# Two-layer network: forgetting attention, spatial gating unit, squared-ReLU MLPs

A Trainium2 kernel in Tile, and a series of changes to it. Each change is traced through the code, then its result is given.

The kernel runs 256 tokens through an attention layer with forget gates, a squared-ReLU MLP, a spatial gating layer and a second MLP, with the residual in `x_res`. All weight matrices but `fox_f` and `sgu_ws` pass as halves of 1024 columns, one per entry of `self.steps`: a half is loaded by the sync queue into one of four `w_stage` slots, or taken from a quad tile in SBUF, then split by ScalarE into `w_hi` and by VectorE into `w_lo`. TensorE multiplies the parts into PSUM banks, and most MLP chunks use seven products on sums of blocks and weight quads in place of eight. `run` walks the steps in order, issues the splits three and four steps ahead, and calls the callbacks that `at` stored for each step. Tile orders the engines by the tiles that each instruction reads and writes, and the pool called `mix` is closed and opened again between attention, MLP and gating.

## The inputs

The reference program's inputs, by name, type and shape:

~~~text
x: float32 [1, 256, 2048]
g_mix: float32 [2, 2048]
g_mlp: float32 [2, 2048]
fox_w_in: float32 [1, 2048, 6160]
fox_b_f: float32 [1, 16]
fox_g_q: float32 [1, 128]
fox_g_k: float32 [1, 128]
fox_w_out: float32 [1, 2048, 2048]
sgu_w_in: float32 [1, 2048, 4096]
sgu_b_in: float32 [1, 4096]
sgu_g_v: float32 [1, 16, 128]
sgu_w_s: float32 [1, 16, 128, 128]
sgu_b_s: float32 [1, 16, 128]
sgu_w_out: float32 [1, 2048, 2048]
mlp_w1: float32 [2, 2048, 8192]
mlp_w2: float32 [2, 8192, 2048]
~~~

## The kernel

This version passes the check below.

~~~python
from contextlib import ExitStack
from itertools import chain, islice
import concourse.bass as bass
import concourse.tile as tile
from concourse import mybir
from concourse.masks import make_identity
F32 = mybir.dt.float32
F32R = mybir.dt.float32r
AF = mybir.ActivationFunctionType
ALU = mybir.AluOpType
AX = mybir.AxisListType
P = 128
D = 2048
S = 256
NT = S // P
KB = D // P
HEADS = 16
HD = D // HEADS
DFF = 4 * D
NSL = 512
GH = 4
EPS = 1e-6
NEG_INF = -1e30
C_GMIX0, C_GMLP0, C_GMIX1, C_GMLP1 = 0, 16, 32, 48
C_GQ, C_GK, C_GV, C_BU, C_BF = 64, 65, 66, 82, 98
N_PAR = 114
HALF = 1024
STAGE_BUFS = 4
SPLIT_BUFS = 4
SPLIT_AHEAD = 3
LOAD_AHEAD = SPLIT_AHEAD + STAGE_BUFS - 1
MC = 8
class Build:
    def __init__(self, tc, ins, out):
        self.tc, self.nc, self.ins, self.out = tc, tc.nc, ins, out
        self.halves = []
        self.steps = []
        self.sums = {}
        self.quads = {}
        self.tasks = {}
        self.split = {}
        self.staged = {}
    def load(self, i):
        if i >= len(self.halves) or i in self.staged or callable(self.halves[i]):
            return
        st = self.p_stage.tile([P, HALF], F32, name="w_stage")
        self.staged[i] = st
        src = self.halves[i]
        for sl in self.pieces(i):
            self.nc.sync.dma_start(out=st[:, sl], in_=src[:, sl])
    def sum_up(self, i):
        for fn in self.sums.get(i, ()):
            fn()
    def split_hi(self, i):
        if i >= len(self.halves):
            return
        if callable(self.halves[i]):
            self.staged[i] = self.halves[i]()
        hi = self.p_split.tile([P, HALF], F32R, name="w_hi", bufs=SPLIT_BUFS + 1)
        self.split[i] = [hi, None]
        for sl in self.pieces(i):
            self.nc.scalar.copy(out=hi[:, sl], in_=self.staged[i][:, sl])
    def split_lo(self, i):
        if i >= len(self.halves):
            return
        st, hi = self.staged[i], self.split[i][0]
        lo = self.split[i][1] = self.p_split.tile([P, HALF], F32R, name="w_lo")
        for sl in self.pieces(i):
            self.nc.vector.tensor_tensor(out=lo[:, sl], in0=st[:, sl], in1=hi[:, sl].bitcast(F32), op=ALU.subtract)
    def pieces(self, i):
        n = 2 if i < 2 else 1
        w = HALF // n
        return [slice(j * w, (j + 1) * w) for j in range(n)]
    def at(self, step, fn):
        self.tasks.setdefault(step, []).append(fn)
    def unit_x(self, chunks, opnd, done, by_token=False):
        nc = self.nc
        acc = []
        for c, src in enumerate(chunks):
            for h in range(2):
                i = len(self.halves)
                self.halves.append(src[:, h * HALF:(h + 1) * HALF])
                def work(i=i, k0=c * 4 + h * 2):
                    if not acc:
                        acc.extend(self.acc() for _ in range(NT))
                    hi, lo = self.split[i]
                    o = getattr(self, opnd)
                    order = [(k, t) for k in range(2) for t in range(NT)]
                    if by_token and k0 == KB - 2:
                        order.sort(key=lambda kt: kt[1])
                    for k, t in order:
                        kb = k0 + k
                        ws = slice(k * NSL, (k + 1) * NSL)
                        xh = o[:, kb, 0, t * P:(t + 1) * P]
                        xl = o[:, kb, 1, t * P:(t + 1) * P]
                        nc.tensor.matmul(out=acc[t], lhsT=xh, rhs=hi[:, ws], start=(kb == 0), stop=False)
                        nc.tensor.matmul(out=acc[t], lhsT=xh, rhs=lo[:, ws], start=False, stop=False)
                        nc.tensor.matmul(out=acc[t], lhsT=xl, rhs=hi[:, ws], start=False, stop=(kb == KB - 1))
                self.steps.append(work)
        last = len(self.steps) - 1
        self.at(last, lambda: done(acc, last))
        return last
    def mm_w(self, i, acc, kb, opnd):
        nc = self.nc
        hi, lo = self.split[i]
        o = getattr(self, opnd)
        ws = slice((kb % 8) * P, (kb % 8 + 1) * P)
        nc.tensor.matmul(out=acc, lhsT=hi[:, ws], rhs=o[:, kb, :, :].rearrange("p a s -> p (a s)"),
                         start=(kb == 0), stop=False)
        nc.tensor.matmul(out=acc[:, 0:S], lhsT=lo[:, ws], rhs=o[:, kb, 0, :], start=False, stop=(kb == KB - 1))
    def chunk_w(self, src, opnd, done):
        i = len(self.halves)
        self.halves += [src[:, 0:HALF], src[:, HALF:]]
        acc = []
        for h in range(2):
            def work(h=h):
                if not acc:
                    acc.append(self.acc())
                for kb in range(8 * h, 8 * h + 8):
                    self.mm_w(i + h, acc[0], kb, opnd)
            self.steps.append(work)
        last = len(self.steps) - 1
        self.at(last, lambda: done(acc[0], last))
        return last
    def acc(self):
        return self.p_acc.tile([P, NSL], F32, name="acc")
    def aux(self):
        return self.p_aux.tile([P, NSL], F32, name="aux")
    def rsqrt(self, ss, n, inv, name):
        nc = self.nc
        v = self.small.tile([P, n], F32, name=name + "_v")
        r = self.small.tile([P, n], F32, name=name)
        nc.vector.tensor_scalar(out=v, in0=ss, scalar1=inv, scalar2=EPS, op0=ALU.mult, op1=ALU.add)
        nc.gpsimd.tensor_tensor(out=r, in0=v, in1=self.mhalf[:, 0:n], op=ALU.pow)
        return r
    def square_sum(self, ss, t, n):
        junk = self.tmp.tile([P, 2, S], F32, name="m_a").rearrange("p a s -> p (a s)")
        self.nc.scalar.activation(out=junk, in_=self.x[:, t, n * NSL:(n + 1) * NSL], func=AF.Square,
                                  accum_out=ss[:, t, n:n + 1])
    def total_rsqrt(self, ss, key):
        tot = self.small.tile([P, NT], F32, name="tot_" + key)
        self.nc.vector.tensor_reduce(out=tot, in_=ss, axis=AX.X, op=ALU.add)
        self.r[key] = self.rsqrt(tot, NT, 1.0 / D, "r_" + key)
    def h_init(self, i):
        for k in (2 * i, 2 * i + 1):
            self.put_scaled(self.xT[:, k * S:(k + 1) * S], C_GMIX0, k)
    def put_scaled(self, src, gcol, kb):
        nc = self.nc
        g = self.par[:, gcol + kb:gcol + kb + 1]
        hi, lo = self.H[:, kb, 0, :], self.H[:, kb, 1, :]
        nc.scalar.activation(out=hi, in_=src, func=AF.Copy, scale=g)
        nc.vector.scalar_tensor_tensor(out=lo, in0=src, scalar=g, in1=hi.bitcast(F32), op0=ALU.mult, op1=ALU.subtract)
    def put_parts(self, src, hi, lo):
        nc = self.nc
        nc.scalar.copy(out=hi, in_=src)
        nc.vector.tensor_tensor(out=lo, in0=src, in1=hi.bitcast(F32), op=ALU.subtract)
    def residual(self, n, acc, scale, out=False):
        nc = self.nc
        for t in range(NT):
            w = NSL // 2 if out and n == 3 else NSL
            for a in range(0, NSL, w):
                c0 = n * NSL + a
                xs, part = self.x[:, t, c0:c0 + w], acc[t][:, a:a + w]
                if scale is None:
                    nc.vector.tensor_tensor(out=xs, in0=part, in1=xs, op=ALU.add)
                else:
                    nc.vector.scalar_tensor_tensor(out=xs, in0=part, scalar=scale[:, t:t + 1], in1=xs,
                                                   op0=ALU.mult, op1=ALU.add)
                if out:
                    nc.sync.dma_start(out=self.out[t * P:(t + 1) * P, c0:c0 + w], in_=xs)
    def next_norm(self, n, step, gcol, key):
        nc = self.nc
        if n == 0:
            self.ss[key] = self.small.tile([P, NT, 4], F32, name="ss_" + key)
        for t in range(NT):
            self.square_sum(self.ss[key], t, n)
        def transposes():
            for i in range(2):
                ps = self.aux()
                for j in range(2):
                    f0 = (4 * n + 2 * i + j) * P
                    for t in range(NT):
                        nc.tensor.transpose(out=ps[:, j * S + t * P:j * S + (t + 1) * P],
                                            in_=self.x[:, t, f0:f0 + P], identity=self.ident)
                for j in range(2):
                    self.put_scaled(ps[:, j * S:(j + 1) * S], gcol, 4 * n + 2 * i + j)
            if n == 3:
                self.total_rsqrt(self.ss[key], key)
        return transposes
    def fox(self):
        nc, ins = self.nc, self.ins
        last = {}
        for g in range(4):
            for w in range(3):
                u = g * 3 + w
                src = [ins["fox_in"][u * 4 + c] for c in range(4)]
                done = (lambda acc, step, g=g, w=w: self.fox_qk(g, w, acc, step)) if w < 2 else (
                    lambda acc, step, g=g: self.fox_v(g, acc, step))
                if u == 0:
                    last[g, w] = self.unit_x(src, "H", lambda acc, step, done=done: self.at(
                        step + 3, lambda: done(acc, step + 3)))
                else:
                    last[g, w] = self.unit_x(src, "H", done)
            s = last[g, 1] + (8 if g == 0 else 5)
            self.at(last[g, 1] + 3, self.fox_mask)
            self.at(s, lambda g=g: self.fox_scores(g, 0))
            self.at(s + 1, lambda g=g: self.fox_scores(g, 1))
            self.at(s + 1, lambda g=g: self.fox_softmax(g))
            self.at(s + 5, lambda g=g: self.fox_pT(g, 0))
            self.at(s + 6, lambda g=g: self.fox_pT(g, 1))
            self.at(s + 7, lambda g=g: self.fox_av(g, 0))
            self.at(s + 8, lambda g=g: self.fox_av(g, 1))
        self.at(2, self.x_norm)
        self.at(9, self.alloc_a)
        self.at(3, self.fox_f)
        self.at(12, self.fox_f_gate)
        self.at(14, self.fox_c)
    def alloc_a(self):
        self.A = self.p_a.tile([P, KB, 2, S], F32R, name="A")
    def x_norm(self):
        nc = self.nc
        ss = self.small.tile([P, NT, 4], F32, name="ss_mix0")
        for t in range(NT):
            nc.sync.dma_start(out=self.x[:, t, :], in_=self.ins["x"][:, t * D:(t + 1) * D])
        def stats():
            for t in range(NT):
                for n in range(4):
                    self.square_sum(ss, t, n)
            self.total_rsqrt(ss, "mix0")
        self.at(8, stats)
    def fox_f(self):
        nc = self.nc
        wf = self.att.tile([P, GH, S + P], F32, name="scores").rearrange("p h s -> p (h s)")
        wf = wf[:, 0:KB * HEADS].rearrange("p (k h) -> p k h", h=HEADS)
        nc.sync.dma_start(out=wf, in_=self.ins["fox_f"].rearrange("p (k h) -> p k h", h=HEADS))
        f = self.att.tile([P, KB, 2, HEADS], F32R, name="f_parts")
        sel = self.small.tile([2 * HEADS, HEADS], F32, name="sel")
        z = self.att.tile([P, GH, S + P], F32, name="probsT").rearrange("p h s -> p (h s)")[0:2 * HEADS, 0:2 * S]
        def parts():
            self.put_parts(wf, f[:, :, 0, :], f[:, :, 1, :])
            i = self.ident[0:2 * HEADS, :]
            nc.vector.tensor_tensor(out=sel, in0=i[:, 0:HEADS], in1=i[:, HEADS:2 * HEADS], op=ALU.add)
        def products():
            ps = self.aux()
            for kb in range(KB):
                nc.tensor.matmul(out=ps[0:2 * HEADS, :], lhsT=f[:, kb, :, :].rearrange("p a h -> p (a h)"),
                                 rhs=self.H[:, kb, :, :].rearrange("p a s -> p (a s)"),
                                 start=(kb == 0), stop=(kb == KB - 1))
            nc.scalar.copy(out=z, in_=ps[0:2 * HEADS, :])
        def by_token():
            ps = self.zf = self.aux()
            for t in range(NT):
                for a in range(2):
                    nc.tensor.matmul(out=ps[:, t * HEADS:(t + 1) * HEADS], lhsT=z[:, a * S + t * P:a * S + (t + 1) * P],
                                     rhs=sel, start=(a == 0), stop=(a == 1))
        self.at(self.now + 4, parts)
        self.at(self.now + 6, products)
        self.at(self.now + 8, by_token)
    def fox_f_gate(self):
        nc = self.nc
        n = NT * HEADS
        T = lambda name: self.small.tile([P, n], F32, name=name)
        z, az, e, u, d, l, r = (T("f_" + c) for c in "zaeudlr")
        r0 = self.r["mix0"]
        for t in range(NT):
            sl = slice(t * HEADS, (t + 1) * HEADS)
            nc.vector.scalar_tensor_tensor(out=z[:, sl], in0=self.zf[:, sl], scalar=r0[:, t:t + 1],
                                           in1=self.par[:, C_BF:C_BF + HEADS], op0=ALU.mult, op1=ALU.add)
        nc.vector.scalar_tensor_tensor(out=az, in0=z, scalar=-1.0, in1=z, op0=ALU.mult, op1=ALU.max)
        nc.scalar.activation(out=e, in_=az, func=AF.Exp, scale=-1.0)
        nc.vector.tensor_scalar(out=u, in0=e, scalar1=1.0, scalar2=None, op0=ALU.add)
        nc.scalar.activation(out=l, in_=u, func=AF.Ln)
        nc.vector.scalar_tensor_tensor(out=d, in0=u, scalar=-1.0, in1=e, op0=ALU.add, op1=ALU.subtract)
        nc.vector.reciprocal(out=r, in_=u)
        nc.vector.tensor_tensor(out=d, in0=d, in1=r, op=ALU.mult)
        nc.vector.tensor_tensor(out=l, in0=l, in1=d, op=ALU.subtract)
        logf = self.logf = T("logf")
        nc.vector.scalar_tensor_tensor(out=logf, in0=z, scalar=0.0, in1=l, op0=ALU.min, op1=ALU.subtract)
    def fox_c(self):
        nc = self.nc
        l0, l1 = self.logf[:, 0:HEADS], self.logf[:, HEADS:2 * HEADS]
        U, one = self.UO[:, 0:P], self.UO[:, P:2 * P]
        ps = self.aux()
        nc.tensor.matmul(out=ps[:, 0:HEADS], lhsT=U, rhs=l0, start=True, stop=True)
        nc.tensor.matmul(out=ps[:, HEADS:2 * HEADS], lhsT=one, rhs=l0, start=True, stop=False)
        nc.tensor.matmul(out=ps[:, HEADS:2 * HEADS], lhsT=U, rhs=l1, start=False, stop=True)
        self.c = self.small.tile([P, NT * HEADS], F32, name="c_tok")
        nc.vector.tensor_copy(out=self.c, in_=ps[:, 0:NT * HEADS])
        pt = self.aux()
        nc.tensor.matmul(out=pt[0:HEADS, 0:S], lhsT=l0, rhs=self.UO, start=True, stop=False)
        nc.tensor.matmul(out=pt[0:HEADS, P:S], lhsT=l1, rhs=U, start=False, stop=True)
        nct = self.att.tile([P, GH, P], F32, name="tt0").rearrange("p h s -> p (h s)")[0:HEADS, 0:S]
        nc.vector.tensor_scalar(out=nct, in0=pt[0:HEADS, 0:S], scalar1=-1.0, scalar2=None, op0=ALU.mult)
        nc.gpsimd.dma_start(out=self.c_dram, in_=nct)
    def fox_bias(self, g):
        nc = self.nc
        self.cb = self.att.tile([P, GH, S], F32, name="cb")
        rows = self.c_dram[g * GH:(g + 1) * GH, :].rearrange("h s -> (h s)").unsqueeze(0)
        nc.gpsimd.dma_start(out=self.cb.rearrange("p h s -> p (h s)"), in_=rows.broadcast_to([P, GH * S]))
    def fox_mask(self):
        nc, cb = self.nc, self.cb
        t0 = self.t0 = self.att.tile([P, GH, P], F32, name="tt0")
        tri = self.tri.unsqueeze(1).broadcast_to([P, GH, P])
        nc.gpsimd.tensor_tensor(out=t0, in0=cb[:, :, 0:P], in1=tri, op=ALU.add)
        nc.gpsimd.tensor_tensor(out=cb[:, :, P:S], in0=cb[:, :, P:S], in1=tri, op=ALU.add)
    def fox_qk(self, g, w, acc, step):
        nc = self.nc
        r0 = self.r["mix0"]
        nm = "qk"[w]
        q = self.att.tile([P, NT * GH, HD], F32, name="qk_nat")
        sq = self.att.tile([P, NT * GH, HD], F32, name="qk_sq")
        for t in range(NT):
            nc.scalar.activation(out=q[:, t * GH:(t + 1) * GH, :].rearrange("p h d -> p (h d)"), in_=acc[t],
                                 func=AF.Copy, scale=r0[:, t:t + 1])
        nc.vector.tensor_tensor(out=sq, in0=q, in1=q, op=ALU.mult)
        ss = self.small.tile([P, NT * GH], F32, name="ss_qk")
        nc.vector.tensor_reduce(out=ss, in_=sq, axis=AX.X, op=ALU.add)
        r = self.rsqrt(ss, NT * GH, 1.0 / HD, "r_qk")
        qT = self.att.tile([P, GH, S], F32, name=nm + "T")
        setattr(self, nm + "T", qT)
        def norm():
            nc.vector.tensor_tensor(out=sq, in0=q, in1=r.unsqueeze(2).broadcast_to([P, NT * GH, HD]), op=ALU.mult)
        def transposes():
            for hp in range(2):
                ps = self.aux()
                for j in range(2):
                    for t in range(NT):
                        nc.tensor.transpose(out=ps[:, j * S + t * P:j * S + (t + 1) * P],
                                            in_=sq[:, t * GH + 2 * hp + j, :], identity=self.ident)
                o = qT[:, 2 * hp:2 * hp + 2, :].rearrange("p h s -> p (h s)")
                if w == 0:
                    nc.scalar.activation(out=o, in_=ps, func=AF.Copy, scale=self.gq)
                else:
                    nc.vector.tensor_scalar(out=o, in0=ps, scalar1=self.par[:, C_GK:C_GK + 1], scalar2=None,
                                            op0=ALU.mult)
        self.at(step + 1, norm)
        self.at(step + 3, transposes)
        if w == 0:
            self.at(step + (5 if g == 0 else 4), lambda: self.fox_bias(g))
    def fox_v(self, g, acc, step):
        r0 = self.r["mix0"]
        self.v = self.att.tile([P, NT, GH * HD], F32, name="v_nat")
        for t in range(NT):
            self.nc.scalar.activation(out=self.v[:, t, :], in_=acc[t], func=AF.Copy, scale=r0[:, t:t + 1])
    def fox_scores(self, g, hp):
        nc = self.nc
        if hp == 0:
            self.s = self.att.tile([P, GH, S + P], F32, name="scores")
        p0, p1 = self.aux(), self.aux()
        for j in range(2):
            h = 2 * hp + j
            nc.tensor.matmul(out=p0[:, j * P:(j + 1) * P], lhsT=self.qT[:, h, 0:P], rhs=self.kT[:, h, 0:P],
                             start=True, stop=True)
            nc.tensor.matmul(out=p1[:, j * S:(j + 1) * S], lhsT=self.qT[:, h, P:S], rhs=self.kT[:, h, :],
                             start=True, stop=True)
        for j in range(2):
            h = 2 * hp + j
            c0 = self.c[:, g * GH + h:g * GH + h + 1]
            c1 = self.c[:, HEADS + g * GH + h:HEADS + g * GH + h + 1]
            nc.vector.scalar_tensor_tensor(out=self.s[:, h, 0:P], in0=p0[:, j * P:(j + 1) * P], scalar=c0,
                                           in1=self.t0[:, h, :], op0=ALU.add, op1=ALU.add)
            nc.vector.scalar_tensor_tensor(out=self.s[:, h, P:P + S], in0=p1[:, j * S:(j + 1) * S], scalar=c1,
                                           in1=self.cb[:, h, :], op0=ALU.add, op1=ALU.add)
    def fox_softmax(self, g):
        nc, s = self.nc, self.s
        parts = (slice(0, P), slice(P, P + S))
        nmax = self.small.tile([P, 2, GH], F32, name="nmax")
        den = self.small.tile([P, 2, GH], F32, name="den")
        rden = self.small.tile([P, 2, GH], F32, name="rden")
        for t, sl in enumerate(parts):
            nc.vector.tensor_reduce(out=nmax[:, t, :], in_=s[:, :, sl], axis=AX.X, op=ALU.max, negate=True)
            for h in range(GH):
                nc.scalar.activation(out=s[:, h, sl], in_=s[:, h, sl], func=AF.Exp, bias=nmax[:, t, h:h + 1],
                                     accum_out=den[:, t, h:h + 1])
        def norm():
            nc.vector.reciprocal(out=rden, in_=den)
            for t, sl in enumerate(parts):
                w = sl.stop - sl.start
                nc.vector.tensor_tensor(out=s[:, :, sl], in0=s[:, :, sl],
                                        in1=rden[:, t, :].unsqueeze(2).broadcast_to([P, GH, w]), op=ALU.mult)
        self.at(self.now + 2, norm)
    def fox_pT(self, g, hp):
        nc = self.nc
        if hp == 0:
            self.pT = self.att.tile([P, GH, S + P], F32, name="probsT")
        for h in (2 * hp, 2 * hp + 1):
            ps = self.aux()
            for b in range(3):
                nc.tensor.transpose(out=ps[:, b * P:(b + 1) * P], in_=self.s[:, h, b * P:(b + 1) * P],
                                    identity=self.ident)
            nc.scalar.copy(out=self.pT[:, h, :], in_=ps[:, 0:S + P])
    def fox_av(self, g, hp):
        nc = self.nc
        ps = self.aux()
        for j in range(2):
            h = 2 * hp + j
            nc.tensor.matmul(out=ps[:, j * S:(j + 1) * S], lhsT=self.v[:, 0, h * HD:(h + 1) * HD],
                             rhs=self.pT[:, h, 0:S], start=True, stop=False)
            nc.tensor.matmul(out=ps[:, j * S + P:(j + 1) * S], lhsT=self.v[:, 1, h * HD:(h + 1) * HD],
                             rhs=self.pT[:, h, S:S + P], start=False, stop=True)
        kb = g * GH + 2 * hp
        src = ps.rearrange("p (h s) -> p h s", s=S)
        self.put_parts(src, self.A[:, kb:kb + 2, 0, :], self.A[:, kb:kb + 2, 1, :])
    def out_proj(self, name, gcol, key):
        for n in range(4):
            def done(acc, step, n=n):
                self.residual(n, acc, None)
                tr = self.next_norm(n, step, gcol, key)
                self.at(step + (2 if n < 3 else 1), tr)
            self.unit_x([self.ins[name][n * 4 + c] for c in range(4)], "A", done)
    def pair_w3(self, srcs, done, late=False):
        nc = self.nc
        i = len(self.halves)
        acc = []
        index = {}
        def run(parts, new):
            for c, h in new:
                index[c, h] = len(self.halves)
                self.halves.append(srcs[c][:, h * HALF:(h + 1) * HALF])
            def work():
                if not acc:
                    if late:
                        acc.extend(self.acc()[:, 0:S] for _ in range(2))
                    else:
                        bank = self.acc()
                        acc.extend((bank[:, 0:S], bank[:, S:2 * S], bank))
                for c, a, b in parts:
                    for kb in range(a, b):
                        hi, lo = self.split[index[c, kb // 8]]
                        ws = slice((kb % 8) * P, (kb % 8 + 1) * P)
                        xh, xl = self.H[:, kb, 0, :], self.H[:, kb, 1, :]
                        nc.tensor.matmul(out=acc[c], lhsT=hi[:, ws], rhs=xh, start=(kb == 0), stop=False)
                        nc.tensor.matmul(out=acc[c], lhsT=hi[:, ws], rhs=xl, start=False, stop=False)
                        nc.tensor.matmul(out=acc[c], lhsT=lo[:, ws], rhs=xh, start=False, stop=(kb == KB - 1))
            self.steps.append(work)
        if late:
            run([(0, 0, 8)], [(0, 0)])
            yield
            run([(0, 8, 12), (1, 0, 4)], [(0, 1)])
            yield
            run([(1, 4, 12)], [(1, 0)])
            yield
            run([(0, 12, 16), (1, 12, 16)], [(1, 1)])
        else:
            for c in range(2):
                for h in range(2):
                    run([(c, 8 * h, 8 * h + 8)], [(c, h)])
                    if (c, h) != (1, 1):
                        yield
        self.at(len(self.steps) - 1, lambda: done(acc))
        yield
    def relu2(self, c, p):
        nc = self.nc
        rb2 = self.rb.unsqueeze(1).broadcast_to([P, 2, S])
        def done(acc):
            a = self.tmp.tile([P, 2, S], F32, name="m_a")
            if len(acc) == 3:
                nc.vector.scalar_tensor_tensor(out=a, in0=acc[2].rearrange("p (b s) -> p b s", s=S), scalar=0.0, in1=rb2,
                                               op0=ALU.max, op1=ALU.mult)
            else:
                for j in range(2):
                    nc.vector.scalar_tensor_tensor(out=a[:, j, :], in0=acc[j], scalar=0.0, in1=self.rb,
                                                   op0=ALU.max, op1=ALU.mult)
            nc.scalar.activation(out=a, in_=a, func=AF.Square)
            o = self.A[:, 8 * (c % 2):8 * (c % 2) + 8, :, :].rearrange("p (q k) a s -> p q k a s", q=2)[:, :, p, :, :]
            nc.scalar.copy(out=o[:, :, 0, :], in_=a)
            self.at(self.now + 1, lambda: self.quarters(c, p, a, o))
        return done
    def quarters(self, c, p, a, o):
        nc = self.nc
        nc.vector.tensor_tensor(out=o[:, :, 1, :], in0=a, in1=o[:, :, 0, :].bitcast(F32), op=ALU.subtract)
        s = self.sp.tile([P, 4, P], F32, name="sums")
        a11, a21, a12, a22 = a[:, 0, 0:P], a[:, 0, P:S], a[:, 1, 0:P], a[:, 1, P:S]
        nc.vector.tensor_tensor(out=s[:, 0], in0=a22, in1=a21, op=ALU.subtract)
        nc.vector.scalar_tensor_tensor(out=s[:, 1], in0=s[:, 0], scalar=-1.0, in1=a11, op0=ALU.mult, op1=ALU.subtract)
        nc.vector.tensor_tensor(out=s[:, 2], in0=a11, in1=a21, op=ALU.subtract)
        nc.vector.tensor_tensor(out=s[:, 3], in0=a12, in1=s[:, 1], op=ALU.add)
        d = self.SC[:, c % 2, p, :, :, :]
        nc.scalar.copy(out=d[:, :, 0, :], in_=s)
        self.at(self.now + 1, lambda: nc.vector.tensor_tensor(out=d[:, :, 1, :], in0=s, in1=d[:, :, 0, :].bitcast(F32),
                                                              op=ALU.subtract))
    def token_r(self, key):
        nc = self.nc
        r = self.r[key]
        dg = self.tmp.tile([P, 2, S], F32, name="m_a")[:, 0, :]
        for t in range(NT):
            nc.vector.tensor_scalar(out=dg[:, t * P:(t + 1) * P], in0=self.ident, scalar1=r[:, t:t + 1], scalar2=None,
                                    op0=ALU.mult)
        ps = self.aux()
        nc.tensor.matmul(out=ps[:, 0:S], lhsT=self.UO[:, P:2 * P], rhs=dg, start=True, stop=True)
        nc.scalar.copy(out=self.rb, in_=ps[:, 0:S])
    def add_x(self, t, n, bank, op=ALU.add, out=False):
        for a in range(0, NSL, NSL // 2 if out == 2 else NSL):
            w = NSL // 2 if out == 2 else NSL
            xs = self.x[:, t, n * NSL + a:n * NSL + a + w]
            self.nc.vector.tensor_tensor(out=xs, in0=xs, in1=bank[:, a:a + w], op=op)
            if out:
                self.nc.sync.dma_start(out=self.out[t * P:(t + 1) * P, n * NSL + a:n * NSL + a + w], in_=xs)
    def w2_quad(self, l, c, n, q):
        return self.ins["w2"][((l * MC + c) // 2 * 4 + n) * 4 + c % 2 * 2 + q]
    def sum_unit(self, l, c, u, out):
        nc = self.nc
        n0, n1 = 2 * u, 2 * u + 1
        bank, quad = {}, {}
        first, last = {}, {}
        def blk(q, t):
            def get(k):
                b = 8 * (c % 2) + 4 * q + k
                return self.A[:, b, 0, t * P:(t + 1) * P], self.A[:, b, 1, t * P:(t + 1) * P]
            return get
        def summed(n):
            return lambda k: (self.SC[:, c % 2, k, n, 0, :], self.SC[:, c % 2, k, n, 1, :])
        plan = (("p1", "Q", 0, "b11", blk(0, 0), ((0, n0, ALU.add),)),
                ("p3", "C12", 0, "b22", summed(3), ((0, n1, ALU.add),)),
                ("p2", "C11", 0, "b21", blk(1, 0), ((0, n0, ALU.add),)),
                ("p6", "Q", 1, "b22", summed(1), ((1, n0, ALU.add),)),
                ("p7", "R", 0, "b11", summed(2), ((1, n1, ALU.subtract),)),
                ("p5", "Q", 2, "b12", summed(0), ((0, n1, ALU.subtract), (1, n1, ALU.subtract))),
                ("p4", "R", 1, "b21", blk(1, 1), ((1, n0, ALU.add),)))
        ends = {(0, n0, "C11"): 1, (0, n1, "Q"): 1, (1, n0, "R"): 2, (1, n1, "Q"): 1}
        for name, bname, before, b, x, adds in plan:
            for j in range(2):
                i = len(self.halves)
                self.halves.append(lambda b=b, j=j: quad[b][:, j * HALF:(j + 1) * HALF])
                def work(i=i, j=j, bname=bname, before=before, x=x):
                    if bname not in bank:
                        bank[bname] = self.aux() if bname in "QR" else self.acc()
                    hi, lo = self.split[i]
                    for k in range(2):
                        xh, xl = x(2 * j + k)
                        ws = slice(k * NSL, (k + 1) * NSL)
                        for m, (s, w) in enumerate(((xh, hi), (xh, lo), (xl, hi))):
                            nc.tensor.matmul(out=bank[bname], lhsT=s, rhs=w[:, ws], start=(before == j == k == m == 0),
                                             stop=(j == k == 1 and m == 2), skip_group_check=True)
                self.steps.append(work)
                step = len(self.steps) - 1
                first.setdefault(name, step)
                last[name] = step
                if j == 1:
                    for t, n, op in adds:
                        self.at(step + 1, lambda t=t, n=n, op=op, bname=bname: self.add_x(
                            t, n, bank[bname], op, out and ends.get((t, n, bname), 0)))
                yield
        def load(b, n, q):
            t = quad[b] = self.sp.tile([P, 2 * HALF], F32, name=b)
            nc.sync.dma_start(out=t, in_=self.w2_quad(l, c, n, q))
        ahead = dict(b11=9, b22=9, b21=9, b12=13)
        for b, n, q, use, free in (("b11", n0, 0, "p1", "p7"), ("b22", n1, 1, "p3", "p6"), ("b21", n0, 1, "p2", "p4"),
                                   ("b12", n1, 0, "p2", "p5")):
            step = max(first[use] - SPLIT_AHEAD - ahead[b], self.free.get(b, 0), 0)
            self.quads.setdefault(step, []).append(lambda b=b, n=n, q=q: load(b, n, q))
            self.free[b] = last[free] - SPLIT_AHEAD + 1
            if b == "b12":
                self.quads.setdefault(step + 3, []).append(lambda: nc.gpsimd.dma_start(
                    out=quad["b12"], in_=self.w2_quad(l, c, n0, 0), accum_op=ALU.add))
        def sums(o, x, y, op):
            return lambda: nc.vector.tensor_tensor(out=quad[o], in0=quad[x], in1=quad[y], op=op)
        def dma_sum(o, x):
            return lambda: nc.gpsimd.dma_start(out=quad[o], in_=quad[x], accum_op=ALU.add)
        t2 = first["p6"] - 1
        self.sums.setdefault(t2, []).append(sums("b22", "b22", "b12", ALU.add))
        self.sums.setdefault(first["p7"] - 1, []).append(sums("b11", "b22", "b11", ALU.subtract))
        self.sums.setdefault(t2 + 2, []).append(dma_sum("b21", "b22"))
        assert t2 > last["p3"] and t2 + 1 > last["p2"] and first["p7"] - 1 > last["p1"]
    def plain_unit(self, l, c, u, out, ended):
        nc = self.nc
        for n in (2 * u, 2 * u + 1):
            acc = []
            for q in range(2):
                for h in range(2):
                    i = len(self.halves)
                    self.halves.append(self.w2_quad(l, c, n, q)[:, h * HALF:(h + 1) * HALF])
                    def work(i=i, q=q, h=h, acc=acc, n=n):
                        if not acc:
                            acc.extend(self.acc() for _ in range(NT))
                        hi, lo = self.split[i]
                        order = [(k, t) for k in range(2) for t in range(NT)]
                        for k, t in order:
                            b = 8 * (c % 2) + 4 * q + 2 * h + k
                            xh, xl = (self.A[:, b, a, t * P:(t + 1) * P] for a in range(2))
                            ws = slice(k * NSL, (k + 1) * NSL)
                            for m, (s, w) in enumerate(((xh, hi), (xh, lo), (xl, hi))):
                                nc.tensor.matmul(out=acc[t], lhsT=s, rhs=w[:, ws], start=(q == h == k == m == 0),
                                                 stop=(q == h == k == 1 and m == 2))
                    self.steps.append(work)
                    if (q, h) == (1, 1):
                        step = len(self.steps) - 1
                        def done(acc=acc, n=n, step=step):
                            for t in range(NT):
                                self.add_x(t, n, acc[t], out=out)
                            if ended:
                                ended(n, step)
                        self.at(step, done)
                    yield
    def first(self, l, c):
        for p in range(4):
            b = (l * MC + c) * 8 + p
            yield from self.pair_w3([self.ins["w1"][b], self.ins["w1"][b + 4]], self.relu2(c, p), late=c == p == 0)
    @staticmethod
    def merge(a, na, b, nb):
        i = j = 0
        while i < na or j < nb:
            if j >= nb or (i < na and i * nb <= j * na):
                next(a)
                i += 1
            else:
                next(b)
                j += 1
        for g in (a, b):
            assert next(g, None) is None
    def mlp(self, l, key, gcol, nkey):
        s0 = len(self.steps)
        self.free = dict.fromkeys(("b11", "b12", "b21", "b22"), s0 + 1)
        def begin():
            self.end_mix()
            self.sp = self.mix()
            self.SC = self.sp.tile([P, 2, 4, 4, 2, P], F32R, name="SC")
        self.at(s0, begin)
        self.at(s0 + 3, lambda: self.token_r(key))
        def ended(n, step):
            self.at(step + 2, self.next_norm(n, step, gcol, nkey))
        for _ in self.first(l, 0):
            pass
        for c in range(MC):
            if c < MC - 1:
                second = chain(self.sum_unit(l, c, 0, False), self.sum_unit(l, c, 1, False))
                self.merge(self.first(l, c + 1), 16, second, 28)
                continue
            out = nkey is None
            self.merge(self.plain_unit(l, c, 0, out, None if out else ended), 8, self.sum_unit(l, c, 1, out), 14)
            if not out:
                e = len(self.steps) - 1
                for n in range(2, 4):
                    self.at(e - 1 + n, lambda n=n, e=e: self.at(e + 1 + n, self.next_norm(n, 0, gcol, nkey)))
    def sgu(self):
        nc, ins = self.nc, self.ins
        s0 = len(self.steps)
        self.at(s0 + 1, self.sgu_load)
        for n in range(4):
            self.unit_x([ins["sgu_v"][n * 4 + c] for c in range(4)], "H",
                        lambda acc, step, n=n: self.sgu_v(n, acc, step))
        self.at(s0 + 14, lambda: self.token_r("mix1"))
        for kb in range(16):
            self.chunk_w(ins["sgu_u"][kb], "H", lambda acc, step, kb=kb: self.sgu_u(kb, acc, step))
        self.out_proj("sgu_out", C_GMLP1, "mlp1")
    def sgu_load(self):
        nc = self.nc
        self.end_mix()
        self.sg = self.mix()
        self.wsT = self.sg.tile([P, 16, P], F32, name="wsT")
        nc.sync.dma_start(out=self.wsT, in_=self.ins["sgu_ws"])
        self.mixT = self.sg.tile([P, 16, S], F32, name="mixT")
        self.at(self.now + 5, lambda: nc.vector.tensor_tensor(
            out=self.wsT, in0=self.wsT, in1=self.UO[:, 0:P].unsqueeze(1).broadcast_to([P, 16, P]), op=ALU.mult))
    def sgu_v(self, n, acc, step):
        nc = self.nc
        r = self.r["mix1"]
        bv = self.sg.tile([P, NSL], F32, name="bv")
        bs = self.sg.tile([P, 4, P], F32, name="bs")
        nc.scalar.dma_start(out=bv, in_=self.ins["sgu_bv"][n])
        nc.scalar.dma_start(out=bs, in_=self.ins["sgu_bs"][n])
        v = self.sg.tile([P, NT, 4, HD], F32, name="v_sg")
        sq = self.sg.tile([P, NT, 4, HD], F32, name="v_sq")
        for t in range(NT):
            vt = v[:, t].rearrange("p g d -> p (g d)")
            nc.vector.scalar_tensor_tensor(out=vt, in0=acc[t], scalar=r[:, t:t + 1], in1=bv, op0=ALU.mult,
                                           op1=ALU.add)
            nc.scalar.activation(out=vt, in_=vt, func=AF.Gelu_apprx_tanh)
        ss = self.small.tile([P, NT * 4], F32, name="ss_v")
        v8, sq8 = v.rearrange("p t g d -> p (t g) d"), sq.rearrange("p t g d -> p (t g) d")
        def norm1():
            nc.vector.tensor_tensor(out=sq8, in0=v8, in1=v8, op=ALU.mult)
            nc.vector.tensor_reduce(out=ss, in_=sq8, axis=AX.X, op=ALU.add)
            self.rv = self.rsqrt(ss, NT * 4, 1.0 / HD, "r_v")
        def norm2():
            nc.vector.tensor_tensor(out=sq8, in0=v8, in1=self.rv.unsqueeze(2).broadcast_to([P, NT * 4, HD]),
                                    op=ALU.mult)
        def mix():
            for gp in range(2):
                ps = self.aux()
                for j in range(2):
                    g = 2 * gp + j
                    for t in range(NT):
                        nc.tensor.matmul(out=ps[:, j * S + t * P:j * S + (t + 1) * P], lhsT=sq[:, t, g, :],
                                         rhs=self.wsT[:, 4 * n + g, :], start=True, stop=True)
                for j in range(2):
                    g = 2 * gp + j
                    gv = self.par[:, C_GV + 4 * n + g:C_GV + 4 * n + g + 1]
                    nc.vector.scalar_tensor_tensor(
                        out=self.mixT[:, 4 * n + g, :].rearrange("p (t s) -> p t s", t=NT),
                        in0=ps[:, j * S:(j + 1) * S].rearrange("p (t s) -> p t s", t=NT), scalar=gv,
                        in1=bs[:, g, :].unsqueeze(1).broadcast_to([P, NT, P]), op0=ALU.mult, op1=ALU.add)
        self.at(step + 1, norm1)
        self.at(step + 3, norm2)
        self.at(step + 5, mix)
    def sgu_u(self, kb, acc, step):
        nc = self.nc
        part = self.tmp.tile([P, 2, S], F32, name="m_a")[:, 0, :]
        a = self.sg.tile([P, S], F32, name="u_a", bufs=3)
        nc.scalar.copy(out=part, in_=acc[:, S:2 * S])
        nc.vector.tensor_tensor(out=a, in0=acc[:, 0:S], in1=part, op=ALU.add)
        nc.vector.tensor_tensor(out=a, in0=a, in1=self.rb, op=ALU.mult)
        def gelu():
            nc.scalar.activation(out=a, in_=a, func=AF.Gelu_apprx_tanh, bias=self.par[:, C_BU + kb:C_BU + kb + 1])
        def gate():
            nc.vector.tensor_tensor(out=a, in0=a, in1=self.mixT[:, kb, :], op=ALU.mult)
        def parts():
            self.put_parts(a, self.A[:, kb, 0, :], self.A[:, kb, 1, :])
        self.at(step + 1, gelu)
        self.at(step + 2, gate)
        self.at(step + 3, parts)
    def run(self):
        tc, nc, ins = self.tc, self.nc, self.ins
        with ExitStack() as ctx:
            pool = lambda name, bufs, **kw: ctx.enter_context(tc.tile_pool(name=name, bufs=bufs, **kw))
            const = pool("const", 1)
            self.p_stage = pool("stage", STAGE_BUFS)
            self.p_split = pool("split", SPLIT_BUFS)
            self.small = pool("small", 1)
            self.tmp = pool("tmp", 2)
            dram = pool("dram", 1, space=bass.MemoryType.DRAM)
            self.p_acc = pool("acc", 4, space=bass.MemoryType.PSUM)
            self.p_aux = pool("aux", 4, space=bass.MemoryType.PSUM)
            self.p_a = pool("a", 1)
            mix = ctx.enter_context(ExitStack())
            self.mix = lambda: mix.enter_context(tc.tile_pool(name="mix", bufs=1))
            self.end_mix = mix.close
            self.att = self.mix()
            self.ss, self.r = {}, {}
            self.H = const.tile([P, KB, 2, S], F32R, name="H")
            self.x = const.tile([P, NT, D], F32, name="x_res")
            self.par = const.tile([P, N_PAR], F32, name="par")
            self.c_dram = dram.tile([HEADS, S], F32, name="c_dram")
            self.ident = const.tile([P, P], F32, name="ident")
            self.tri = const.tile([P, P], F32, name="tri")
            self.UO = const.tile([P, 2 * P], F32, name="UO")
            self.mhalf = const.tile([P, 8], F32, name="mhalf")
            self.gq = const.tile([P, 1], F32, name="gq")
            self.rb = const.tile([P, S], F32, name="rb")
            self.fox()
            self.out_proj("fox_out", C_GMLP0, "mlp0")
            self.mlp(0, "mlp0", C_GMIX1, "mix1")
            self.sgu()
            self.mlp(1, "mlp1", None, None)
            staged = [i for i, src in enumerate(self.halves) if not callable(src)]
            self.loads = {}
            for m, i in enumerate(staged):
                if m >= LOAD_AHEAD:
                    self.loads.setdefault(staged[m - STAGE_BUFS] - SPLIT_AHEAD + 1, []).append(i)
            with tc.manual_schedule():
                nc.scalar.dma_start(out=self.par, in_=ins["par"])
                nc.vector.memset(self.UO, 1.0)
                nc.vector.memset(self.mhalf, -0.5)
                xT = self.xT = self.p_a.tile([P, 2 * KB * S], F32, name="A")
                for i in range(KB // 2):
                    sl = slice(2 * i * S, 2 * (i + 1) * S)
                    nc.sync.dma_start(out=xT[:, sl], in_=ins["xT"][:, sl])
                    if i < STAGE_BUFS:
                        self.load(i)
                nc.scalar.copy(out=self.gq, in_=self.mhalf[:, 0:1])
                warm = self.aux()
                for i in range(4):
                    nc.tensor.matmul(out=warm[:, 0:2 * P], lhsT=self.UO[:, 0:P], rhs=self.UO, start=True, stop=True)
                make_identity(nc, self.ident)
                nc.gpsimd.memset(self.tri, 0.0)
                nc.gpsimd.affine_select(out=self.tri, in_=self.tri, compare_op=ALU.is_ge, fill=NEG_INF, base=0,
                                        pattern=[[-1, P]], channel_multiplier=1)
                nc.gpsimd.affine_select(out=self.UO[:, 0:P], in_=self.UO[:, 0:P], compare_op=ALU.is_ge, fill=0.0,
                                        base=0, pattern=[[1, P]], channel_multiplier=-1)
                for i in range(STAGE_BUFS, LOAD_AHEAD):
                    self.load(i)
                for i in range(SPLIT_AHEAD):
                    self.h_init(i)
                    self.split_hi(i)
                    self.split_lo(i)
                nc.vector.tensor_scalar(out=self.gq, in0=self.par[:, C_GQ:C_GQ + 1], scalar1=float(HD) ** -0.5,
                                        scalar2=None, op0=ALU.mult)
                self.split_hi(SPLIT_AHEAD)
                i = 0
                while i < len(self.steps) or any(s >= i for s in self.tasks):
                    self.now = i
                    for fn in self.quads.get(i, ()):
                        fn()
                    for j in self.loads.get(i, ()):
                        self.load(j)
                    if i + SPLIT_AHEAD < KB // 2:
                        self.h_init(i + SPLIT_AHEAD)
                    self.split_lo(i + SPLIT_AHEAD)
                    self.sum_up(i + SPLIT_AHEAD + 1)
                    self.split_hi(i + SPLIT_AHEAD + 1)
                    if i < len(self.steps):
                        self.steps[i]()
                    for fn in self.tasks.get(i, ()):
                        fn()
                    i += 1
def _x_chunks(w):
    n = w.shape[1] // NSL
    v = w.reshape(4, 4, P, n, NSL).transpose(3, 0, 2, 1, 4)
    return v.reshape(n * 4, P, 4 * NSL)
def _w_chunks(w):
    n = w.shape[1] // P
    return w.reshape(KB, P, n, P).transpose(2, 1, 0, 3).reshape(n, P, KB * P)
def _lay_out(i):
    import numpy as np
    cols = lambda a: np.reshape(a, (-1, P)).T
    wi = i["fox_w_in"][0]
    qkv = wi[:, :3 * D].reshape(D, 3, 4, NSL).transpose(0, 2, 1, 3).reshape(D, 3 * D)
    sw, sb = i["sgu_w_in"][0], i["sgu_b_in"][0]
    par = [cols(i["g_mix"][0]), cols(i["g_mlp"][0]), cols(i["g_mix"][1]), cols(i["g_mlp"][1]),
           cols(i["fox_g_q"][0]), cols(i["fox_g_k"][0]), cols(i["sgu_g_v"][0]), cols(sb[:D]),
           np.broadcast_to(i["fox_b_f"][0], (P, HEADS))]
    x = i["x"][0]
    a = {
        "x": x.reshape(NT, P, D).transpose(1, 0, 2).reshape(P, NT * D),
        "xT": x.T.reshape(KB, P, S).transpose(1, 0, 2).reshape(P, KB * S),
        "par": np.concatenate(par, axis=1),
        "fox_in": _x_chunks(qkv),
        "fox_f": wi[:, 3 * D:].reshape(KB, P, HEADS).transpose(1, 0, 2).reshape(P, KB * HEADS),
        "fox_out": _x_chunks(i["fox_w_out"][0]),
        "w1": np.concatenate([_w_chunks(w) for w in i["mlp_w1"]]),
        "w2": np.concatenate([_x_chunks(w) for l in i["mlp_w2"] for w in l.reshape(4, D, D)]),
        "sgu_v": _x_chunks(sw[:, D:]),
        "sgu_u": _w_chunks(sw[:, :D]),
        "sgu_out": _x_chunks(i["sgu_w_out"][0]),
        "sgu_ws": i["sgu_w_s"][0].transpose(2, 0, 1),
        "sgu_bv": np.broadcast_to(sb[D:].reshape(4, 1, NSL), (4, P, NSL)),
        "sgu_bs": np.broadcast_to(i["sgu_b_s"][0].reshape(4, 1, 4, P), (4, P, 4, P)),
    }
    return {k: np.ascontiguousarray(v) for k, v in a.items()}
def kernel(**inputs):
    import numpy as np
    import concourse.bacc as bacc
    from concourse.bass_utils import run_bass_kernel_spmd
    laid = _lay_out({k: np.asarray(v) for k, v in inputs.items()})
    nc = bacc.Bacc("TRN2", target_bir_lowering=False, num_devices=1)
    arrays, ins = {}, {}
    for name, a in laid.items():
        arrays[f"in_{name}"] = a
        ins[name] = nc.dram_tensor(f"in_{name}", a.shape, mybir.dt.from_np(a.dtype), kind="ExternalInput").ap()
    out = nc.dram_tensor("out_0", (S, D), F32, kind="ExternalOutput").ap()
    with tile.TileContext(nc) as tc:
        Build(tc, ins, out).run()
    r = run_bass_kernel_spmd(nc, [arrays], core_ids=[0])
    return r.results[0]["out_0"].reshape(1, S, D)
~~~

## The check

Each version is built for the chip and then run in the instruction-level simulator with its race detector on. The run must end, and the outputs must be finite and agree with the reference within bounds. A version can fail by a data race (a PSUM bank conflict among them), a semaphore race, a deadlock, NaN or inf, wrong values, a read of memory that it has not written, or a refusal by the build. The simulator fills memory that was never written with NaN and refuses most reads of bytes that still belong to an earlier tile. Tile gives a tile its slot at its first write; tiles of one tag take their slots in the order in which the code first writes them, while other ready work may be reordered; a deadlock over slots is found when the kernel is built.

## Change 1, to the kernel above

~~~diff
--- before.py
+++ after.py
@@ -650,8 +650,8 @@
         self.wsT = self.sg.tile([P, 16, P], F32, name="wsT")
         nc.sync.dma_start(out=self.wsT, in_=self.ins["sgu_ws"])
         self.mixT = self.sg.tile([P, 16, S], F32, name="mixT")
-        self.at(self.now + 5, lambda: nc.vector.tensor_tensor(
-            out=self.wsT, in0=self.wsT, in1=self.UO[:, 0:P].unsqueeze(1).broadcast_to([P, 16, P]), op=ALU.mult))
+        nc.vector.tensor_tensor(out=self.wsT, in0=self.wsT,
+                                in1=self.UO[:, 0:P].unsqueeze(1).broadcast_to([P, 16, P]), op=ALU.mult)
     def sgu_v(self, n, acc, step):
         nc = self.nc
         r = self.r["mix1"]
@@ -748,15 +748,15 @@
                 if m >= LOAD_AHEAD:
                     self.loads.setdefault(staged[m - STAGE_BUFS] - SPLIT_AHEAD + 1, []).append(i)
             with tc.manual_schedule():
-                nc.scalar.dma_start(out=self.par, in_=ins["par"])
-                nc.vector.memset(self.UO, 1.0)
-                nc.vector.memset(self.mhalf, -0.5)
+                nc.gpsimd.dma_start(out=self.par, in_=ins["par"])
                 xT = self.xT = self.p_a.tile([P, 2 * KB * S], F32, name="A")
                 for i in range(KB // 2):
                     sl = slice(2 * i * S, 2 * (i + 1) * S)
                     nc.sync.dma_start(out=xT[:, sl], in_=ins["xT"][:, sl])
                     if i < STAGE_BUFS:
                         self.load(i)
+                nc.gpsimd.memset(self.UO, 1.0)
+                nc.gpsimd.memset(self.mhalf, -0.5)
                 nc.scalar.copy(out=self.gq, in_=self.mhalf[:, 0:1])
                 warm = self.aux()
                 for i in range(4):
~~~

The change moves the `par` load to the gpsimd queue, issues the `UO` and `mhalf` memsets on gpsimd after the `xT` loads, and masks `wsT` directly after its DMA in `sgu_load`. Two things are to be checked: whether every read of `UO` and `mhalf` comes after their memsets, and whether the multiply in `sgu_load` waits for the `sgu_ws` load without holding up work that this load needs.

The fills are `nc.gpsimd.memset(self.UO, 1.0)` and `nc.gpsimd.memset(self.mhalf, -0.5)`. The lines above them load `par`, `xT` and four weight halves, and touch neither tile. Next comes the copy into `gq`, which reads `mhalf`, then the four warm matmuls, which read `UO`, then the `affine_select` on `UO[:, 0:P]`. The `pow` in `rsqrt` runs inside the step loop. Each reader follows its memset in the code, so Tile makes it wait for that write.

In `sgu_load` the DMA writes `wsT` and the multiply has `in0=self.wsT`, so VectorE waits for the load, and its later work waits behind. The load needs the closed pool's space: the last MLP step is `s0 - 1`, its `split_lo` was issued at `s0 - 4`, and `end_mix` runs at `s0 + 1`. The weight loads ahead on the sync queue need stage slots, and each is issued one iteration after the `split_lo` that frees its slot. All that the load waits for stands before the multiply.

Verdict: it passes the check.

Result: the version passed the check.

## Change 2, on top of change 1

~~~diff
--- before.py
+++ after.py
@@ -1,5 +1,4 @@
 from contextlib import ExitStack
-from itertools import chain, islice
 import concourse.bass as bass
 import concourse.tile as tile
 from concourse import mybir
@@ -30,6 +29,7 @@
 SPLIT_AHEAD = 3
 LOAD_AHEAD = SPLIT_AHEAD + STAGE_BUFS - 1
 MC = 8
+UNITS = (2, 2, 2, 2, 2, 2, 2, 0)
 class Build:
     def __init__(self, tc, ins, out):
         self.tc, self.nc, self.ins, self.out = tc, tc.nc, ins, out
@@ -469,6 +469,8 @@
     def quarters(self, c, p, a, o):
         nc = self.nc
         nc.vector.tensor_tensor(out=o[:, :, 1, :], in0=a, in1=o[:, :, 0, :].bitcast(F32), op=ALU.subtract)
+        if not (self.by_sums(c, 0) or self.by_sums(c, 1)):
+            return
         s = self.sp.tile([P, 4, P], F32, name="sums")
         a11, a21, a12, a22 = a[:, 0, 0:P], a[:, 0, P:S], a[:, 1, 0:P], a[:, 1, P:S]
         nc.vector.tensor_tensor(out=s[:, 0], in0=a22, in1=a21, op=ALU.subtract)
@@ -517,7 +519,7 @@
                 ("p7", "R", 0, "b11", summed(2), ((1, n1, ALU.subtract),)),
                 ("p5", "Q", 2, "b12", summed(0), ((0, n1, ALU.subtract), (1, n1, ALU.subtract))),
                 ("p4", "R", 1, "b21", blk(1, 1), ((1, n0, ALU.add),)))
-        ends = {(0, n0, "C11"): 1, (0, n1, "Q"): 1, (1, n0, "R"): 2, (1, n1, "Q"): 1}
+        ends = ((0, n0, "C11"), (0, n1, "Q"), (1, n0, "R"), (1, n1, "Q"))
         for name, bname, before, b, x, adds in plan:
             for j in range(2):
                 i = len(self.halves)
@@ -587,11 +589,19 @@
                         step = len(self.steps) - 1
                         def done(acc=acc, n=n, step=step):
                             for t in range(NT):
-                                self.add_x(t, n, acc[t], out=out)
+                                self.add_x(t, n, acc[t], out=out and (2 if n == 3 else 1))
                             if ended:
                                 ended(n, step)
                         self.at(step, done)
                     yield
+    def by_sums(self, c, u):
+        return UNITS[c] > u
+    def second(self, l, c, out, ended):
+        for u in range(2):
+            if self.by_sums(c, u):
+                yield from self.sum_unit(l, c, u, out)
+            else:
+                yield from self.plain_unit(l, c, u, out, ended)
     def first(self, l, c):
         for p in range(4):
             b = (l * MC + c) * 8 + p
@@ -616,26 +626,29 @@
             self.sp = self.mix()
             self.SC = self.sp.tile([P, 2, 4, 4, 2, P], F32R, name="SC")
         self.at(s0, begin)
-        self.at(s0 + 3, lambda: self.token_r(key))
+        self.at(s0 + 2, lambda: self.token_r(key))
         def ended(n, step):
             self.at(step + 2, self.next_norm(n, step, gcol, nkey))
         for _ in self.first(l, 0):
             pass
         for c in range(MC):
+            n2 = sum(14 if self.by_sums(c, u) else 8 for u in range(2))
+            end = c == MC - 1
+            g2 = self.second(l, c, end and nkey is None, ended if end and nkey is not None else None)
             if c < MC - 1:
-                second = chain(self.sum_unit(l, c, 0, False), self.sum_unit(l, c, 1, False))
-                self.merge(self.first(l, c + 1), 16, second, 28)
+                self.merge(self.first(l, c + 1), 16, g2, n2)
                 continue
-            out = nkey is None
-            self.merge(self.plain_unit(l, c, 0, out, None if out else ended), 8, self.sum_unit(l, c, 1, out), 14)
-            if not out:
-                e = len(self.steps) - 1
-                for n in range(2, 4):
-                    self.at(e - 1 + n, lambda n=n, e=e: self.at(e + 1 + n, self.next_norm(n, 0, gcol, nkey)))
+            for j in range(n2):
+                next(g2)
+            assert next(g2, None) is None
+            e = len(self.steps) - 1
+            if self.by_sums(c, 0) and nkey is not None:
+                for n in range(2):
+                    self.at(e - 5 + n, lambda n=n, e=e: self.at(e - 3 + n, self.next_norm(n, 0, gcol, nkey)))
     def sgu(self):
         nc, ins = self.nc, self.ins
         s0 = len(self.steps)
-        self.at(s0 + 1, self.sgu_load)
+        self.at(s0 - 11, self.sgu_load)
         for n in range(4):
             self.unit_x([ins["sgu_v"][n * 4 + c] for c in range(4)], "H",
                         lambda acc, step, n=n: self.sgu_v(n, acc, step))
~~~

The change selects summed or plain units per chunk through `UNITS`, makes the last chunk plain, turns `ends` into a tuple, and runs `token_r` and `sgu_load` earlier. Two things are to be checked: whether every use of tiles from `self.sp` is issued before `sgu_load` closes that pool at `s0 - 11`, and whether `ends.get` is never evaluated now that `ends` is a tuple.

`UNITS[7]` is 0, so chunk 7 gives 16 plain steps, `s0 - 16` to `s0 - 1`. The 28 summed steps of chunk 6 are merged with the 16 of `first` for chunk 7, and the last of these 44 is `s0 - 17`. Its matmuls are the last use of chunk 6's summed operands; its quad half was split in iterations `s0 - 21` and `s0 - 20`. The `add_x` at `s0 - 16` reads a PSUM bank. For chunk 7 `quarters` returns before `self.sp.tile`. Every use of `self.sp` is thus issued before `s0 - 11`, and the `wsT` load and its multiply wait only for earlier work.

`sum_unit` is reached only where `by_sums(c, u)` holds, which means `c` below 7. Its `out` is `end and nkey is None`, and `end` is `c == MC - 1`, so `out` is False. The expression `out and ends.get((t, n, bname), 0)` stops at `out`. `token_r` at `s0 + 2` follows `total_rsqrt` at `s0` and precedes the first read of `rb` at `s0 + 3`.

Verdict: it passes the check.

Result: the version passed the check.

## Change 3, on top of change 2

~~~diff
--- before.py
+++ after.py
@@ -541,7 +541,7 @@
                 if j == 1:
                     for t, n, op in adds:
                         self.at(step + 1, lambda t=t, n=n, op=op, bname=bname: self.add_x(
-                            t, n, bank[bname], op, out and ends.get((t, n, bname), 0)))
+                            t, n, bank[bname], op, out and (t, n, bname) in ends))
                 yield
         def load(b, n, q):
             t = quad[b] = self.sp.tile([P, 2 * HALF], F32, name=b)
@@ -577,6 +577,8 @@
                             acc.extend(self.acc() for _ in range(NT))
                         hi, lo = self.split[i]
                         order = [(k, t) for k in range(2) for t in range(NT)]
+                        if out and n == 3 and q == h == 1:
+                            order.sort(key=lambda kt: kt[1])
                         for k, t in order:
                             b = 8 * (c % 2) + 4 * q + 2 * h + k
                             xh, xl = (self.A[:, b, a, t * P:(t + 1) * P] for a in range(2))
@@ -648,7 +650,7 @@
     def sgu(self):
         nc, ins = self.nc, self.ins
         s0 = len(self.steps)
-        self.at(s0 - 11, self.sgu_load)
+        self.at(s0 + 1, self.sgu_load)
         for n in range(4):
             self.unit_x([ins["sgu_v"][n * 4 + c] for c in range(4)], "H",
                         lambda acc, step, n=n: self.sgu_v(n, acc, step))
@@ -663,8 +665,8 @@
         self.wsT = self.sg.tile([P, 16, P], F32, name="wsT")
         nc.sync.dma_start(out=self.wsT, in_=self.ins["sgu_ws"])
         self.mixT = self.sg.tile([P, 16, S], F32, name="mixT")
-        nc.vector.tensor_tensor(out=self.wsT, in0=self.wsT,
-                                in1=self.UO[:, 0:P].unsqueeze(1).broadcast_to([P, 16, P]), op=ALU.mult)
+        self.at(self.now + 5, lambda: nc.vector.tensor_tensor(
+            out=self.wsT, in0=self.wsT, in1=self.UO[:, 0:P].unsqueeze(1).broadcast_to([P, 16, P]), op=ALU.mult))
     def sgu_v(self, n, acc, step):
         nc = self.nc
         r = self.r["mix1"]
~~~

The change tests membership in `ends`, orders the last matmuls of the final `plain_unit` by token tile, returns `sgu_load` to `s0 + 1`, and delays the `wsT` mask by five steps. Two things are to be checked: whether each `acc[t]` bank still gets its `start` matmul first and its `stop` matmul last, and whether `wsT` is masked before `mix` in `sgu_v` reads it.

For one `n`, each `acc[t]` gets 4 steps of 2 values of `k` and 3 of `m`, 24 matmuls. `start` is set at `q == h == k == m == 0`, in the first step, and `stop` at `q == h == k == 1` with `m == 2`, in the fourth. The sort acts only on the fourth step, where `q == h == 1`. It turns the order of `(k, t)` into (0,0), (1,0), (0,1), (1,1), so for each `t` the value `k` = 0 still precedes `k` = 1. Each `acc` tile is 512 fp32 values, one 2 KiB bank, so moving one tile's matmuls past the other's touches no shared bank. `start` stays first and `stop` last in each.

`sgu_load` runs at `s0 + 1`, after the final MLP step `s0 - 1`, and its mask at `s0 + 6`. The first unit of `sgu_v` ends at `s0 + 7`, so its `mix` runs at `s0 + 12`. DMA, mask and matmul name the same `wsT`, so each waits for the one before. The membership test is not evaluated: `sum_unit` runs only for chunks below 7, with `out` False.

Verdict: it passes the check.

Result: the version passed the check.

## Change 4, on top of change 2

~~~diff
--- before.py
+++ after.py
@@ -462,7 +462,7 @@
                     nc.vector.scalar_tensor_tensor(out=a[:, j, :], in0=acc[j], scalar=0.0, in1=self.rb,
                                                    op0=ALU.max, op1=ALU.mult)
             nc.scalar.activation(out=a, in_=a, func=AF.Square)
-            o = self.A[:, 8 * (c % 2):8 * (c % 2) + 8, :, :].rearrange("p (q k) a s -> p q k a s", q=2)[:, :, p, :, :]
+            o = self.A[:, 8 * (c % 2) + 2 * p:8 * (c % 2) + 2 * p + 2, :, :]
             nc.scalar.copy(out=o[:, :, 0, :], in_=a)
             self.at(self.now + 1, lambda: self.quarters(c, p, a, o))
         return done
@@ -499,7 +499,7 @@
             if out:
                 self.nc.sync.dma_start(out=self.out[t * P:(t + 1) * P, n * NSL + a:n * NSL + a + w], in_=xs)
     def w2_quad(self, l, c, n, q):
-        return self.ins["w2"][((l * MC + c) // 2 * 4 + n) * 4 + c % 2 * 2 + q]
+        return self.ins["w2"][((l * MC + c) * 4 + n) * 2 + q]
     def sum_unit(self, l, c, u, out):
         nc = self.nc
         n0, n1 = 2 * u, 2 * u + 1
@@ -507,7 +507,7 @@
         first, last = {}, {}
         def blk(q, t):
             def get(k):
-                b = 8 * (c % 2) + 4 * q + k
+                b = 8 * (c % 2) + 2 * k + q
                 return self.A[:, b, 0, t * P:(t + 1) * P], self.A[:, b, 1, t * P:(t + 1) * P]
             return get
         def summed(n):
@@ -541,7 +541,7 @@
                 if j == 1:
                     for t, n, op in adds:
                         self.at(step + 1, lambda t=t, n=n, op=op, bname=bname: self.add_x(
-                            t, n, bank[bname], op, out and ends.get((t, n, bname), 0)))
+                            t, n, bank[bname], op, out and (t, n, bname) in ends))
                 yield
         def load(b, n, q):
             t = quad[b] = self.sp.tile([P, 2 * HALF], F32, name=b)
@@ -577,8 +577,10 @@
                             acc.extend(self.acc() for _ in range(NT))
                         hi, lo = self.split[i]
                         order = [(k, t) for k in range(2) for t in range(NT)]
+                        if out and n == 3 and q == h == 1:
+                            order.sort(key=lambda kt: kt[1])
                         for k, t in order:
-                            b = 8 * (c % 2) + 4 * q + 2 * h + k
+                            b = 8 * (c % 2) + 2 * (2 * h + k) + q
                             xh, xl = (self.A[:, b, a, t * P:(t + 1) * P] for a in range(2))
                             ws = slice(k * NSL, (k + 1) * NSL)
                             for m, (s, w) in enumerate(((xh, hi), (xh, lo), (xl, hi))):
@@ -604,8 +606,8 @@
                 yield from self.plain_unit(l, c, u, out, ended)
     def first(self, l, c):
         for p in range(4):
-            b = (l * MC + c) * 8 + p
-            yield from self.pair_w3([self.ins["w1"][b], self.ins["w1"][b + 4]], self.relu2(c, p), late=c == p == 0)
+            b = (l * MC + c) * 8 + 2 * p
+            yield from self.pair_w3([self.ins["w1"][b], self.ins["w1"][b + 1]], self.relu2(c, p), late=c == p == 0)
     @staticmethod
     def merge(a, na, b, nb):
         i = j = 0
@@ -813,6 +815,10 @@
 def _w_chunks(w):
     n = w.shape[1] // P
     return w.reshape(KB, P, n, P).transpose(2, 1, 0, 3).reshape(n, P, KB * P)
+def _quads(w):
+    v = w.reshape(MC, 4, 2, P, 4, NSL).transpose(0, 4, 2, 3, 1, 5)
+    import numpy as np
+    return np.reshape(v, (MC * 8, P, 4 * NSL))
 def _lay_out(i):
     import numpy as np
     cols = lambda a: np.reshape(a, (-1, P)).T
@@ -831,7 +837,7 @@
         "fox_f": wi[:, 3 * D:].reshape(KB, P, HEADS).transpose(1, 0, 2).reshape(P, KB * HEADS),
         "fox_out": _x_chunks(i["fox_w_out"][0]),
         "w1": np.concatenate([_w_chunks(w) for w in i["mlp_w1"]]),
-        "w2": np.concatenate([_x_chunks(w) for l in i["mlp_w2"] for w in l.reshape(4, D, D)]),
+        "w2": np.concatenate([_quads(w) for w in i["mlp_w2"]]),
         "sgu_v": _x_chunks(sw[:, D:]),
         "sgu_u": _w_chunks(sw[:, :D]),
         "sgu_out": _x_chunks(i["sgu_w_out"][0]),
~~~

The change interleaves the two inner halves of each MLP chunk block by block in `A`, `w1` and `w2`, and tests membership in `ends`. Two things are to be checked: whether `relu2`, `blk` and `plain_unit` give the same hidden block to each index of `A`, and whether the rows that `_quads` lays out at `w2_quad`'s index are those that the matmuls pair with these blocks.

In `first`, pair `p` takes `w1` blocks `2 * p` and `2 * p + 1` of the chunk, and `acc[0]` and `acc[1]` become rows 0 and 1 of `a`. `relu2` stores them at `A` indices `2 * p` and `2 * p + 1` past `8 * (c % 2)`, so index i holds hidden block i. `blk` reads `2 * k + q`, and `plain_unit` reads `2 * (2 * h + k) + q`. `quarters` combines rows 0 and 1, blocks `2 * p` and `2 * p + 1`, into `SC` at `p`, which `summed` reads as `k`. All agree on block 2k + q.

`_quads` splits a row number into (c, k, q, row) with sizes 8, 4, 2, 128 and puts the axes in the order c, n, q, row, k, column. The entry is (4c + n)·2 + q, with 64 per layer, which `((l * MC + c) * 4 + n) * 2 + q` names. Column group k holds rows 1024c + 256k + 128q onward, block 2k + q. Half h or j covers groups 2h and 2h + 1, matching `x(2 * j + k)` and `2 * h + k`. The test in `ends` stays behind a False `out`, and the sort on the last step leaves `k` in order within each `acc[t]`.

Verdict: it passes the check.

Result: the version passed the check.

## Change 5, on top of change 2

~~~diff
--- before.py
+++ after.py
@@ -469,8 +469,6 @@
     def quarters(self, c, p, a, o):
         nc = self.nc
         nc.vector.tensor_tensor(out=o[:, :, 1, :], in0=a, in1=o[:, :, 0, :].bitcast(F32), op=ALU.subtract)
-        if not (self.by_sums(c, 0) or self.by_sums(c, 1)):
-            return
         s = self.sp.tile([P, 4, P], F32, name="sums")
         a11, a21, a12, a22 = a[:, 0, 0:P], a[:, 0, P:S], a[:, 1, 0:P], a[:, 1, P:S]
         nc.vector.tensor_tensor(out=s[:, 0], in0=a22, in1=a21, op=ALU.subtract)
@@ -499,7 +497,7 @@
             if out:
                 self.nc.sync.dma_start(out=self.out[t * P:(t + 1) * P, n * NSL + a:n * NSL + a + w], in_=xs)
     def w2_quad(self, l, c, n, q):
-        return self.ins["w2"][((l * MC + c) // 2 * 4 + n) * 4 + c % 2 * 2 + q]
+        return self.ins["w2"][((l * MC + c) * 4 + n) * 2 + q]
     def sum_unit(self, l, c, u, out):
         nc = self.nc
         n0, n1 = 2 * u, 2 * u + 1
@@ -507,7 +505,7 @@
         first, last = {}, {}
         def blk(q, t):
             def get(k):
-                b = 8 * (c % 2) + 4 * q + k
+                b = 8 * (c % 2) + 2 * k + q
                 return self.A[:, b, 0, t * P:(t + 1) * P], self.A[:, b, 1, t * P:(t + 1) * P]
             return get
         def summed(n):
@@ -541,7 +539,7 @@
                 if j == 1:
                     for t, n, op in adds:
                         self.at(step + 1, lambda t=t, n=n, op=op, bname=bname: self.add_x(
-                            t, n, bank[bname], op, out and ends.get((t, n, bname), 0)))
+                            t, n, bank[bname], op, out and (t, n, bname) in ends))
                 yield
         def load(b, n, q):
             t = quad[b] = self.sp.tile([P, 2 * HALF], F32, name=b)
@@ -577,8 +575,10 @@
                             acc.extend(self.acc() for _ in range(NT))
                         hi, lo = self.split[i]
                         order = [(k, t) for k in range(2) for t in range(NT)]
+                        if out and n == 3 and q == h == 1:
+                            order.sort(key=lambda kt: kt[1])
                         for k, t in order:
-                            b = 8 * (c % 2) + 4 * q + 2 * h + k
+                            b = 8 * (c % 2) + 2 * (2 * h + k) + q
                             xh, xl = (self.A[:, b, a, t * P:(t + 1) * P] for a in range(2))
                             ws = slice(k * NSL, (k + 1) * NSL)
                             for m, (s, w) in enumerate(((xh, hi), (xh, lo), (xl, hi))):
@@ -604,8 +604,8 @@
                 yield from self.plain_unit(l, c, u, out, ended)
     def first(self, l, c):
         for p in range(4):
-            b = (l * MC + c) * 8 + p
-            yield from self.pair_w3([self.ins["w1"][b], self.ins["w1"][b + 4]], self.relu2(c, p), late=c == p == 0)
+            b = (l * MC + c) * 8 + 2 * p
+            yield from self.pair_w3([self.ins["w1"][b], self.ins["w1"][b + 1]], self.relu2(c, p), late=c == p == 0)
     @staticmethod
     def merge(a, na, b, nb):
         i = j = 0
@@ -813,6 +813,10 @@
 def _w_chunks(w):
     n = w.shape[1] // P
     return w.reshape(KB, P, n, P).transpose(2, 1, 0, 3).reshape(n, P, KB * P)
+def _quads(w):
+    v = w.reshape(MC, 4, 2, P, 4, NSL).transpose(0, 4, 2, 3, 1, 5)
+    import numpy as np
+    return np.reshape(v, (MC * 8, P, 4 * NSL))
 def _lay_out(i):
     import numpy as np
     cols = lambda a: np.reshape(a, (-1, P)).T
@@ -831,7 +835,7 @@
         "fox_f": wi[:, 3 * D:].reshape(KB, P, HEADS).transpose(1, 0, 2).reshape(P, KB * HEADS),
         "fox_out": _x_chunks(i["fox_w_out"][0]),
         "w1": np.concatenate([_w_chunks(w) for w in i["mlp_w1"]]),
-        "w2": np.concatenate([_x_chunks(w) for l in i["mlp_w2"] for w in l.reshape(4, D, D)]),
+        "w2": np.concatenate([_quads(w) for w in i["mlp_w2"]]),
         "sgu_v": _x_chunks(sw[:, D:]),
         "sgu_u": _w_chunks(sw[:, :D]),
         "sgu_out": _x_chunks(i["sgu_w_out"][0]),
~~~

The change interleaves the hidden blocks in the reads of `A`, in `w1` and in `w2`, and lets `quarters` form its sums for every chunk, the last included. Two things are to be checked: whether the last chunk's writes to `sums` and `SC` are issued before `sgu_load` closes their pool, and whether `_quads`, `w2_quad`, `blk` and `plain_unit` pair each block of `A` with its own rows of `w2`.

The 16 steps of `first` for chunk 7 are merged with the 28 summed steps of chunk 6, and the last of them falls on `s0 - 18`. Its `relu2` callback runs there, `quarters` writes `sums` and the first part of `SC` at `s0 - 17`, and the second part follows at `s0 - 16`. `sgu_load` closes the pool at `s0 - 11`, so these writes are issued before it.

Pair `p` in `first` now takes `w1` blocks `2 * p` and `2 * p + 1`. `relu2` still stores through `rearrange("p (q k) a s -> p q k a s", q=2)` with `p` as k, at indices `p` and 4 + `p`. Indices 0 to 7 thus hold blocks 0, 2, 4, 6, 1, 3, 5, 7. `_quads` and `w2_quad` give column group k of quad q the rows of block 2k + q, while `blk` and `plain_unit` read index 2k + q. For k = 0, q = 1 they read index 1, which holds block 2, against the rows of block 1. Only indices 0 and 7 match, so six of eight blocks meet foreign rows and both MLPs add wrong sums.

Verdict: it gives wrong values.

Result: the version gave wrong values.

~~~text
output 0 (1, 256, 2048): relative error 6.412e-01 (under 2e-2 is asked for); farthest at (0, 252, 1518): -3.964540719985962 for 5.409477710723877
~~~
